# A change to a kernel

A Trainium2 kernel in raw Bass. Each change is traced through the code before it is run; then its result is given, and at the end why.

## The inputs

From the reference program:

~~~python
D_MODEL = 1024
BATCH = 1
SEQ = 256
DEPTH = 2
HEAD_DIM = 64
A_HEADS = 8
A_KV = 2
B_HEADS = 8
B_KV = 2
C_HEADS = 16
D_FF = 2816
GRID_W = 64
Q_BLOCK = 128
WINDOW = 128
NA_KH = 8
NA_KW = 16
ROPE_THETA = 10000.0
EPS = 1e-6
EVEN_IN = (A_HEADS + 2 * A_KV + B_HEADS + 2 * B_KV) * HEAD_DIM
EVEN_OUT = (A_HEADS + B_HEADS) * HEAD_DIM
ODD_IN = 3 * C_HEADS * HEAD_DIM
ODD_OUT = C_HEADS * HEAD_DIM
NEG_INF = -1e30
DEPTH_2 = 1
N_META = 16
BLK = 128
META_BLK = BLK
MLA_HEADS = 6
MLA_Q_RANK = 256
MLA_KV_RANK = 128
MLA_NOPE = 64
MLA_ROPE = 32
MLA_V = 64
DIFF_HEADS = 4
DIFF_QK = 32
DIFF_V = 2 * DIFF_QK
SWA_HEADS = 6
SWA_KV_HEADS = 2
SWA_HD = 64
REL_BUCKETS = 32
REL_MAX_DIST = 128
N_BIAS_HEADS = DIFF_HEADS + SWA_HEADS
D_FF_2 = -(-(8 * D_MODEL) // (3 * 256)) * 256
NEG_INF_2 = -1e30
D_IN = sum(IN_WIDTHS)
IN_OFFSETS = tuple(sum(IN_WIDTHS[:i + 1]) for i in range(len(IN_WIDTHS) - 1))
D_MIX = MLA_HEADS * MLA_V + DIFF_HEADS * DIFF_V + SWA_HEADS * SWA_HD
def setup_inputs(seed=0):
    out = dict(first_inputs(seed))
    for name, value in second_inputs(seed + 1).items():
        if name != "x":
            out[name + "_2"] = value
    return out
def setup_inputs(seed=0):
    import zlib
    import numpy as np
    out = dict(_drawn_inputs(seed))
    spreads = {}
    factors = {'a_q_norm': 5.744,
     'a_k_norm': 6.304,
     'b_sink': 8.0,
     'c_rel_bias': 2.761,
     'attn_norm_2': 3.943,
     'mla_q_norm_2': 8.0,
     'mla_kv_norm_2': 8.0,
     'diff_lambda_2': 64.0,
     'diff_subln_2': 39.177,
     'swa_sinks_2': 43.236,
     'ffn_norm_2': 4.041,
     'final_norm_2': 8.119}
    for name, (base, spread) in spreads.items():
        noise = np.random.default_rng([zlib.crc32(name.encode()), seed]).standard_normal(out[name].shape)
        drawn = base * np.exp(spread * noise) if base else spread * noise
        out[name] = __import__('jax').numpy.asarray(drawn.astype(out[name].dtype))
    for name, factor in factors.items():
        out[name] = (out[name] * factor).astype(out[name].dtype)
    return out
~~~

## The kernel

This version passes the check below. Parts that the changes do not touch are left out, as marked.

~~~python
import math
from contextlib import ExitStack
import numpy as np
import concourse.bass as bass
from concourse import mybir
F32 = mybir.dt.float32
F32R = mybir.dt.float32r
ACT = mybir.ActivationFunctionType
ALU = mybir.AluOpType
AX = mybir.AxisListType
P = 128
D = 1024
SEQ = 256
TT = SEQ // P
KT = D // P
FF = 2816
FT = FF // P
RING = 6
BLK = 1024
# ... lines 20 to 22 left out
GRID_W = 64
ROWS = SEQ // GRID_W
KH, KW = 8, 16
META = 16
KEYS2 = SEQ + META
KEY_AT = (0, P + META)
META_AT = P
SEEN = (P + META, KEYS2)
# ... lines 31 to 33 left out
N_BIAS = 10
REACH = KEYS2 - 1
NB_DIST = REACH + SEQ + 1
# ... lines 37 to 89 left out
        "ident": np.eye(P), "cos1": tiles(c1), "sin1": tiles(s1),
# ... lines 91 to 149 left out
        at = [h in z for z in SWA_PAIRS].index(True)
# ... lines 151 to 160 left out
N_PB = 4
# ... lines 162 to 184 left out
def turn_bank(un):
    return un.t % 2
def diff_bank(pair):
    return 2 + BANK_NO["turned", pair] % 2
# ... lines 189 to 196 stand in the diff
        out += [2 * 416 if kind == "second" and 6 <= i < 10 else BLK for i in range(n)]
    return out
def build(nc, a, out):
    ctx = ExitStack()
    with ctx:
        def sb(name, shape, dt=F32):
            return ctx.enter_context(nc.sbuf_tensor("sb_" + name, shape, dt))
        def sem(name):
            return ctx.enter_context(nc.semaphore(name))
        w_raw = sb("w_raw", [P, RING, BLK])
        w_hi = sb("w_hi", [P, RING, BLK], F32R)
        w_lo = sb("w_lo", [P, RING, BLK], F32R)
# ... lines 209 to 223 left out
        gain_rows = sb("gain_rows", [9 * KT, P])[:, :]
# ... lines 225 to 237 left out
        dist_dram = nc.dram_tensor("dist_dram", [N_BIAS, 2, NB_DIST], F32, kind="Internal").ap()
        near_dram = nc.dram_tensor("near_dram", [16, GRID_W, 2 * ROWS - 1, GRID_W], F32, kind="Internal").ap()
        far_dram = nc.dram_tensor("far_dram", [N_BIAS, SEQ, KEYS2], F32, kind="Internal").ap()
        gu = ctx.enter_context(nc.psum_tensor("gu", [P, 2, 2, 512], F32))
# ... lines 242 to 247 left out
        ident = const_of("ident")
# ... lines 249 to 265 left out
        x_rows = bias_t[:, :, :, :].rearrange("p b t c -> p (b t c)")[:, 0:TT * D].rearrange("p (t c) -> p t c", t=TT)
# ... lines 267 to 301 left out
        q_gain_col, q_gain_swap = small[:, 448:449], small[:, 449:450]
        cq_gain_col, ckv_gain_col = small[:, 456:458], small[:, 458:459]
        r_square, r_scale = small[:, 452:454], small[:, 454:456]
        k_gain, sub_gain = head_gain[:, 0:HD], head_gain[:, HD:2 * HD]
        loaded = [sem(f"loaded{i}") for i in range(RING)]
# ... lines 307 to 313 stand in the diff
        inner_squares, inner_added = sem("inner_squares"), sem("inner_added")
        row_squares = sem("row_squares")
        sums_added, sums_made, mean_ready = sem("sums_added"), sem("sums_made"), sem("mean_ready")
        last_squares, last_gained, low_ready, high_ready, low_stored = (
            sem("last_squares"), sem("last_gained"), sem("low_ready"), sem("high_ready"), sem("low_stored"))
        rows_made, rows_copied, x_scaled = sem("rows_made"), sem("rows_copied"), sem("x_scaled")
        k_turned, k_copied, chunk_ready = sem("k_turned"), sem("k_copied"), sem("chunk_ready")
        latent_scaled, rot_copied, diff_scaled, diff_turned = sem("latent_scaled"), sem("rot_copied"), sem("diff_scaled"), sem("diff_turned")
        rot_half, w_qb_loaded = sem("rot_half"), sem("w_qb_loaded")
        meta_squares, meta_rstd, meta_xn_ready, meta_turned = sem("meta_squares"), sem("meta_rstd"), sem("meta_xn_ready"), sem("meta_turned")
        meta_hi, meta_split, out_squares, out_rstd = sem("meta_hi"), sem("meta_split"), sem("out_squares"), sem("out_rstd")
        half_copied, gu_summed, tanh_done, gated_ready = sem("half_copied"), sem("gu_summed"), sem("tanh_done"), sem("gated_ready")
        hidden_ready, hidden_hi, hidden_split = sem("hidden_ready"), sem("hidden_hi"), sem("hidden_split")
        y_first, dve_step, y_bank = sem("y_first"), sem("dve_step"), sem("y_bank")
        proj_ready, head_sums, head_rstd, prep_done = sem("proj_ready"), sem("head_sums"), sem("head_rstd"), sem("prep_done")
        meta_ready, job_done, job_copied = sem("meta_ready"), sem("job_done"), sem("job_copied")
        meta_exchanged, tile_out = sem("meta_exchanged"), sem("tile_out")
        scores_ready, max_ready, exp_ready = sem("scores_ready"), sem("max_ready"), sem("exp_ready")
        probs_ready, probs_turned, probs_t_ready = sem("probs_ready"), sem("probs_turned"), sem("probs_t_ready")
        pv_done, out_hi, out_split = sem("pv_done"), sem("out_hi"), sem("out_split")
        last_gain_loaded = sem("last_gain_loaded")
        q_table_loaded, even_row_made, even_row_copied = sem("q_table_loaded"), sem("even_row_made"), sem("even_row_copied")
        raw_copied, swapped, q_half, q_ready = sem("raw_copied"), sem("swapped"), sem("q_half"), sem("q_ready")
        keys_squared = sem("keys_squared")
        qk_ready, odd_row_made, odd_row_copied = sem("qk_ready"), sem("odd_row_made"), sem("odd_row_copied")
        near_gathered, near_loaded, near_masked, near_stored = sem("near_gathered"), sem("near_loaded"), sem("near_masked"), sem("near_stored")
        lam_sums, lam_exp, dist_done, dist_ready = sem("lam_sums"), sem("lam_exp"), sem("dist_done"), sem("dist_ready")
        tables_ready, diff_hi, diff_split = sem("tables_ready"), sem("diff_hi"), sem("diff_split")
        row_made, row_copied, scaled = sem("row_made"), sem("row_copied"), sem("scaled")
        expanded, ident_loaded = sem("expanded"), sem("ident_loaded")
        diff_copied, latent_made = sem("diff_copied"), sem("latent_made")
        latent_copied, latent_loaded = sem("latent_copied"), sem("latent_loaded")
        NORMS = [0, 1, 2, 3, 4, 5, 7, 8]
        INDEX = {j: i for i, j in enumerate(NORMS)}
# ... lines 348 to 361 left out
        MIX = {
# ... lines 363 to 370 left out
        META_PROB = {un.u: j % 2 for j, units in enumerate(SECOND_PAIRS) for un in units if not un.diff}
# ... lines 372 to 378 left out
        def score_cols(un, t):
            at = t * SEQ if un.u < SECOND_U[0].u else t * SEEN[0]
            return slice(at, at + width_of(un, t))
# ... lines 382 to 384 left out
        def _(sp):
            def load(n, slot, src, width):
                if not isinstance(n, int) or n >= RING:
                    sp.wait_ge(lo_done, n - RING + 1)
                dst = w_raw[:, slot, 0:width[0] * width[1]].rearrange("p (k c) -> p k c", k=width[0])
                sp.dma_start(dst, src).then_inc(loaded[slot], 16)
            def ffn_loads(n0, gate, up, down):
                gate_v = gate.rearrange("(k p) f -> p k f", p=P)
                up_v = up.rearrange("(k p) f -> p k f", p=P)
                down_v = down.rearrange("(f p) d -> f p d", p=P)
                def columns(n, slot, f):
                    load(n, slot % RING, gate_v[:, :, bass.ds(f * P, P)], (KT, P))
                    load(n + 1, (slot + 1) % RING, up_v[:, :, bass.ds(f * P, P)], (KT, P))
# ... lines 398 to 404 stand in the diff
                    columns(4, 4, 2)
                    rows(6, 6, 0)
                    columns(7, 7, 3)
                    rows(9, 9, 1)
                    first = 1
                with sp.Fori(first, FT // 2 - 1) as i:
                    n = i * 6 + (n0 + 4)
                    columns(n, n0 + 4, i * 2 + 2)
                    rows(n + 2, n0 + 6, i * 2)
                    columns(n + 3, n0 + 7, i * 2 + 3)
                    rows(n + 5, n0 + 9, i * 2 + 1)
# ... lines 416 to 423 stand in the diff
                if step[0] == "mix":
                    w_in, groups, w_out, _, _ = MIX[step[2]]
                    n = FIRST[step[1]]
                    w_in_v = w_in.rearrange("(k p) c -> p k c", p=P)
# ... lines 428 to 435 left out
                    if step[2] == "second":
# ... lines 437 to 448 left out
                        for h0, h1 in SWA_PAIRS:
                            if h1 - h0 == 1:
                                load(n, n % RING, w_in_v[:, :, IN2_SQ + HD * h0:IN2_SQ + HD * h0 + P], (KT, P))
                            else:
                                sp.wait_ge(lo_done, n - RING + 1)
                                dst = w_raw[:, n % RING, :].rearrange("p (k c) -> p k c", k=KT)
                                for i, h in enumerate((h0, h1)):
                                    c0 = IN2_SQ + HD * h
                                    sp.dma_start(dst[:, :, HD * i:HD * i + HD], w_in_v[:, :, c0:c0 + HD]).then_inc(loaded[n % RING], 16)
# ... lines 458 to 470 left out
            sp.wait_ge(xn_ready, 1)
            sp.dma_start(out[0, 0:P, :], xn[:, 0, :]).then_inc(stored, 16)
            sp.wait_ge(high_ready, 1)
            sp.dma_start(out[0, P:2 * P, 512:1024], xn[:, 1, 512:1024]).then_inc(stored, 16)
            sp.wait_ge(stored, 16 * 2)
            sp.wait_ge(low_stored, 16)
        @block.gpsimd
        def _(pool):
# ... lines 479 to 595 left out
            def expand_biases():
                pool.wait_ge(dist_ready, 1)
                pool.dma_start(dist_dram, dist_bias).then_inc(dist_stored, 16)
                pool.wait_ge(dist_stored, 16)
                for at, key, n in ((KEY_AT[0], 0, P), (KEY_AT[1], P, P), (META_AT, -META, META)):
                    table_at = 0 if at == META_AT else NB_DIST
                    src = bass.AP(dist_dram.tensor, table_at + REACH + key, [[2 * NB_DIST, N_BIAS], [-1, SEQ], [1, n]])
                    pool.dma_start(far_dram[:, :, at:at + n], src).then_inc(expanded, 16)
            def near_table():
                pool.wait_ge(x_updated, 4 * INDEX[2] + 4)
                n_rows = 2 * ROWS - 1
                for r in range(n_rows):
                    src = bass.AP(a["c_rel_bias"].tensor, (KH - ROWS + r) * 31 + KW - 1, [[15 * 31, 16], [-1, GRID_W], [1, GRID_W]])
                    pool.dma_start(near_dram[:, :, r, :], src).then_inc(near_gathered, 16)
# ... lines 610 to 625 left out
            def query_tables():
                pool.wait_ge(x_turned, 4)
                pool.wait_ge(row_squares, TT)
                pool.dma_start(q_turned, a["const"][:, N_CONST:N_CONST + N_TURNED]).then_inc(q_table_loaded, 16)
            def load_constants():
                pool.dma_start(const[:, P:], a["const"][:, P:N_CONST]).then_inc(consts_loaded, 16)
                for dst, src in [(k_gain, a["a_k_norm"][0]), (sub_gain, a["diff_subln_2"][0]),
                                 (sinks[:, 0:8], a["b_sink"][0]), (sinks[:, 8:14], a["swa_sinks_2"][0]),
                                 (lam_in, a["diff_lambda_2"][0].rearrange("a b -> (a b)"))]:
                    pool.dma_start(dst, src[None, :].broadcast_to([P, src.shape[0]])).then_inc(consts_loaded, 16)
                for dst, src in [(meta_x[0:META, :], a["meta_tokens_2"]), (onehot[:, 0:NB_DIST], a["onehot"][:, 0:NB_DIST]),
                                 (far_mask, a["onehot"][0:N_BIAS, NB_DIST:]), (onehot[:, NB_DIST:], a["rel_bias_2"])]:
                    pool.dma_start(dst, src).then_inc(consts_loaded, 16)
                g = a["mla_q_norm_2"][0].rearrange("(k z c) -> k z c", c=1, z=P)
                for dst, src in [(cq_gain_col[:, 0:1], g[0]), (cq_gain_col[:, 1:2], g[1]),
                                 (ckv_gain_col, a["mla_kv_norm_2"][0].rearrange("(z c) -> z c", c=1))]:
                    pool.dma_start(dst, src).then_inc(consts_loaded, 16)
                g = a["a_q_norm"][0].rearrange("(z c) -> z c", c=1)
                for head in range(2):
                    pool.dma_start(q_gain_col[HD * head:HD * head + HD, :], g).then_inc(consts_loaded, 16)
                    for c in range(0, HD, 16):
                        at = HD * head + c
                        pool.dma_start(q_gain_swap[at:at + 16, :], g[c ^ 16:(c ^ 16) + 16, :]).then_inc(consts_loaded, 16)
                pool.dma_start(gain_meta, a["attn_norm_2"][0][None, :].broadcast_to([META, D])).then_inc(consts_loaded, 16)
            def axial_tables():
                pool.wait_ge(consts_loaded, 16 * N_CONSTS)
# ... lines 652 to 661 left out
            def load_biases(b0, n):
                pool.wait_ge(expanded, 16 * 3)
                pool.wait_ge(near_stored, 64)
                for b in range(b0, b0 + n):
                    if b >= N_BT:
                        pool.wait_ge(max_ready, LAST_OF_BIAS[b - N_BT] + 1)
                    for i in range(2):
                        if b < 16:
                            dst = bias_t[GRID_W * i:GRID_W * (i + 1), b % N_BT, :, 0:SEQ]
                            src = bass.AP(near_dram.tensor, (b * GRID_W * (2 * ROWS - 1) + ROWS - 1 - i) * GRID_W,
                                          [[(2 * ROWS - 1) * GRID_W, GRID_W], [-2 * GRID_W, TT], [1, SEQ]])
                        else:
                            dst = bias_t[:, b % N_BT, i, 0:SEEN[i]]
                            head = b - 16 if b < 16 + DIFF_H else DIFF_H + SWA_ORDER[b - 16 - DIFF_H]
                            src = far_dram[head, i * P:(i + 1) * P, 0:SEEN[i]]
                        pool.dma_start(dst, src).then_inc(bias_loaded[b % N_BT], 16)
            nc.gpsimd.memset(minus_half, -0.5)
            nc.gpsimd.memset(ones, 1.0).then_inc(ones_set, 1)
# ... lines 680 to 685 stand in the diff
                if step == ("norm", 0):
                    load_constants()
                    axial_tables()
                    query_tables()
# ... lines 690 to 724 left out
        def _(act):
            def split_hi(n, slot, loads, w=BLK, first=False):
# ... lines 727 to 729 left out
                nc.scalar.activation(w_hi[:, slot, 0:w], w_raw[:, slot, 0:w], ACT.Copy).then_inc(hi_done, 1)
            def split_any(n):
                if n < BLOCKS:
                    split_hi(n, n % RING, loads_of(n), WIDTH_OF[n], n < RING)
            def norm(j):
                i, g = INDEX[j], GAIN_COL[j]
                if j == 0:
                    c = RSTD_COL[0]
                    def squares_of(t):
                        nc.scalar.activation(xn[:, t, :], x_rows[:, t, :], ACT.Square, accum_out=sq_sum[:, c + t:c + t + 1]).then_inc(row_squares, 1)
                    def gained(b):
                        act.wait_ge(x_turned, b + 1)
# ... lines 742 to 757 stand in the diff
                    return
                if j == 1:
                    act.wait_ge(gain_ready, 3)
                for b in range(4):
                    act.wait_ge(x_updated, 4 * i + b + 1)
                    for k in (2 * b, 2 * b + 1):
                        nc.scalar.activation(act_t[:, k, 0:SEQ], x[:, k, :], ACT.Copy, scale=gain_t[:, g + k:g + k + 1]).then_inc(h_hi, 1)
                    nc.scalar.activation(x_sq[:, b, :], x_bank(b), ACT.Square).then_inc(squares, 1)
                if j == 7:
                    g6 = GAIN_COL[INNER]
                    for b in range(4):
                        for c, k in enumerate((2 * b, 2 * b + 1)):
                            ins = nc.scalar.activation(inner_sq[:, b, c * SEQ:(c + 1) * SEQ], x[:, k, :], ACT.Square, scale=gain_t[:, g6 + k:g6 + k + 1])
                        ins.then_inc(inner_squares, 1)
            def meta_square():
                act.wait_ge(consts_loaded, 16 * N_CONSTS)
                c = RSTD_COL[META_NORM]
                nc.scalar.activation(meta_xn[0:META, :], meta_x[0:META, :], ACT.Square, accum_out=sq_sum[0:META, c:c + 1]).then_inc(meta_squares, 1)
            def meta_to_hi():
                act.wait_ge(meta_turned, 1)
                src = y[:, 2, 0:KT * META].rearrange("p (k c) -> p k c", k=KT)
                for d in range(2):
                    ins = nc.scalar.activation(meta_v[:, :, d, d, :], src, ACT.Copy)
                ins.then_inc(meta_hi, 1)
            def final_norm():
# ... lines 783 to 792 left out
                nc.scalar.activation(xn[:, 1, 0:512], xn[:, 1, 0:512], ACT.Copy, scale=rstd[:, c + 1:c + 2]).then_inc(low_ready, 1)
                act.wait_ge(low_ready, 1)
                act.dma_start(out[0, P:2 * P, 0:512], xn[:, 1, 0:512]).then_inc(low_stored, 16)
            def copy_half(n, b, w):
                act.wait_ge(block_used, n + 1)
                nc.scalar.activation(halves[:, b, w, :], gu[:, b, w, SEQ:2 * SEQ], ACT.Copy).then_inc(half_copied, 1)
# ... lines 799 to 801 left out
            def hidden_to_hi(tile, n_free, b, h=None):
# ... lines 803 to 805 left out
                nc.scalar.activation(hid_t[:, b if h is None else h, 0, :], hidden[:, b, :], ACT.Copy).then_inc(hidden_hi, 1)
            def ffn(n0, tile0):
# ... lines 808 to 811 left out
                nc.scalar.activation(rstd_row, y[:, 0, 0:SEQ], ACT.Copy).then_inc(row_copied, 1)
# ... lines 813 to 882 left out
            def finish_unit(un):
                if un.diff:
# ... lines 885 to 887 left out
                    nc.scalar.activation(dst, y[:, 2 + out_bank(un), 0:P].rearrange("p (t c) -> p t c", t=TT), ACT.Copy).then_inc(diff_copied, 1)
# ... lines 889 to 936 left out
            def second_mix(n0):
# ... lines 938 to 962 left out
                for j, pair in enumerate(SECOND_PAIRS):
# ... lines 964 to 981 left out
                    if j == 3:
                        act.wait_ge(k_turned, 3)
                        nc.scalar.activation(kt[:, 2, :], gu[:, 1, 1, 0:KEYS2], ACT.Copy).then_inc(k_copied, 1)
# ... lines 985 to 994 left out
                    if j == 6:
                        for i in range(2):
                            act.wait_ge(diff_turned, i + 1)
                            nc.scalar.activation(out_pair("second", 3 + i)[:, 0:SEQ], y[:, diff_bank(i), 0:SEQ], ACT.Copy).then_inc(diff_hi, 1)
# ... lines 999 to 1018 left out
            def even_mix(n0):
# ... lines 1020 to 1030 left out
                nc.scalar.activation(row6, y[:, 0, 0:SEQ], ACT.Copy).then_inc(even_row_copied, 1)
# ... lines 1032 to 1049 left out
                def keys(i):
                    act.wait_ge(job_done, i + 1)
                    act.wait_ge(dist_stored, 16)
                    at = 2 - 2 * i
                    nc.scalar.activation(kt[:, at:at + 2, 0:SEQ], gu[:, 1, 1, :].rearrange("p (a c) -> p a c", a=2), ACT.Copy).then_inc(job_copied, 1)
# ... lines 1055 to 1082 left out
            def mix(kind, n0):
# ... lines 1084 to 1089 left out
                _, groups, _, units, g0 = MIX[kind]
# ... lines 1091 to 1093 left out
                for j, (c0, w) in enumerate(groups):
# ... lines 1095 to 1101 left out
                    for t in range(TT):
                        ins = nc.scalar.activation(wcol(t, to, w), gu[:, j % 2, t, 0:w], ACT.Copy, scale=over_rms[t])
                    ins.then_inc(proj_ready, 1)
                    if kind == "odd" and j == 0:
                        act.wait_ge(odd_row_made, 1)
                        nc.scalar.activation(row6, y[:, 0, 0:SEQ], ACT.Copy).then_inc(odd_row_copied, 1)
                n = odd_attention(n)
                for k in range(KT - 3):
                    split_any(n)
                    n += 1
            WIDTH_OF = widths()
# ... lines 1113 to 1122 stand in the diff
                if step[0] == "norm":
                    norm(step[1])
                    if step[1] > 0:
                        for n in range(BLOCKS_BEFORE[INDEX[step[1]]] + AHEAD - 2, BLOCKS_BEFORE[INDEX[step[1]]] + AHEAD):
# ... lines 1127 to 1131 left out
            final_norm()
        @block.vector
        def _(dve):
# ... lines 1135 to 1139 left out
            def split_lo(n, slot, w=BLK):
                dve.wait_ge(hi_done, n + 1)
                nc.vector.tensor_tensor(w_lo[:, slot, 0:w], w_raw[:, slot, 0:w], w_hi[:, slot, 0:w].bitcast(F32),
                                        ALU.subtract).then_inc(lo_done, 1)
            def split_any(n):
                if n < BLOCKS:
                    split_lo(n, n % RING, WIDTH_OF[n])
# ... lines 1147 to 1155 left out
            def to_x(version, b, scale):
                if version == 0:
                    dve.wait_ge(x_turned, b + 1)
                    ins = nc.vector.tensor_copy(x_bank(b), y[:, b, :])
                else:
# ... lines 1161 to 1164 left out
                    src = mixed({2: "even", 5: "odd", 7: "second"}.get(version, "ffn"), b)
                    if version == 7 and b == 0:
                        dve.wait_ge(x_scaled, 2)
                    ins = nc.vector.scalar_tensor_tensor(out=x_bank(b), in0=src, scalar=scale, in1=x_bank(b), op0=ALU.mult, op1=ALU.add)
                ins.then_inc(x_updated, 1)
            def to_lo(j, b):
                i, g = INDEX[j], GAIN_COL[j]
                for k in (2 * b, 2 * b + 1):
                    dve.wait_ge(h_hi, 8 * i + k + 1)
                    nc.vector.scalar_tensor_tensor(out=act_t[:, k, SEQ:], in0=x[:, k, :], scalar=gain_t[:, g + k:g + k + 1],
                                                   in1=act_t[:, k, 0:SEQ].bitcast(F32), op0=ALU.mult, op1=ALU.subtract).then_inc(h_split, 1)
            def opening_lo(b):
                for e in range(2):
                    k = 2 * b + e
                    dve.wait_ge(h_hi, 2 * b + 2)
# ... lines 1180 to 1194 stand in the diff
                to_lo(j, 0)
                to_x(i, 2, scale)
                to_lo(j, 1)
                to_x(i, 3, scale)
# ... lines 1199 to 1219 left out
            def inner_scale(ks):
                dve.wait_ge(rows_copied, 1)
                g = GAIN_COL[INNER]
                for k in ks:
# ... lines 1224 to 1231 left out
            def meta_to_lo():
                dve.wait_ge(meta_hi, 1)
                src = y[:, 2, 0:KT * META].rearrange("p (k c) -> p k c", k=KT)
                for d in range(2):
                    ins = nc.vector.tensor_tensor(meta_v[:, :, d, 1 - d, :], src, meta_v[:, :, d, d, :].bitcast(F32), ALU.subtract)
                ins.then_inc(meta_split, 1)
            def final_norm():
# ... lines 1239 to 1243 left out
                for h in range(2):
                    cols = slice(h * 512, (h + 1) * 512)
                    dve.wait_ge(last_squares, h + 1)
                    nc.vector.tensor_tensor(xn[:, 1, cols], y[:, 2 + h, :], gain_last[:, cols], ALU.mult).then_inc(last_gained, 1)
# ... lines 1248 to 1265 left out
            def hidden_to_lo(tile, b, h=None):
                dve.wait_ge(hidden_hi, tile + 1)
                h = b if h is None else h
                nc.vector.tensor_tensor(hid_t[:, h, 1, :], hidden[:, b, :], hid_t[:, h, 0, :].bitcast(F32),
                                        ALU.subtract).then_inc(hidden_split, 1)
# ... lines 1271 to 1492 left out
            def scores(un):
# ... lines 1494 to 1500 left out
                src = gu[:, un.u % 2, 0, :]
# ... lines 1502 to 1544 left out
            def pair_lo(un):
                dve.wait_ge(out_hi, PAIR_NO[un.u] + 1)
                dst = out_of(un)
                nc.vector.tensor_tensor(dst[:, SEQ:], y[:, 2 + out_bank(un), 0:SEQ], dst[:, 0:SEQ].bitcast(F32),
                                        ALU.subtract).then_inc(out_split, 1)
# ... lines 1550 to 1594 left out
            def diff_lo(i):
                dve.wait_ge(diff_hi, i + 1)
                dst = out_pair("second", 3 + i)
                nc.vector.tensor_tensor(dst[:, SEQ:], y[:, diff_bank(i), 0:SEQ], dst[:, 0:SEQ].bitcast(F32),
                                        ALU.subtract).then_inc(diff_split, 1)
            def sinks_lambda_distances():
                dve.wait_ge(consts_loaded, 16 * N_CONSTS)
# ... lines 1602 to 1610 left out
            def finish_lambda():
                dve.wait_ge(lam_exp, 1)
                chain(nc.vector.tensor_tensor(lam, lam_e[:, 1:2], lam_e[:, 0:1], ALU.subtract))
                chain(nc.vector.tensor_scalar(lam, lam, -LAM_INIT, None, ALU.add))
            def mix(kind, n0):
                _, groups, _, units, _ = MIX[kind]
# ... lines 1617 to 1637 left out
            for step in PLAN:
                if step[0] in ("ffn", "mix"):
                    next_n = FIRST[step[1] + (2 if step[0] == "mix" else 1)] + AHEAD if step[1] < 10 else BLOCKS
                if step[0] == "norm":
# ... lines 1642 to 1645 left out
                    if j == 0:
                        for n in range(2, AHEAD - 1):
                            split_lo(n, n)
                        for b in range(4):
                            to_x(0, b, scale)
                        split_lo(AHEAD - 1, AHEAD - 1)
# ... lines 1652 to 1663 left out
            final_norm()
        @block.tensor
        def _(pe):
            def busy(n):
                for _ in range(n):
                    nc.tensor.matmul(gu[:, 1, 0, 0:P], ones, ones, start=True, stop=True)
            def first_transposes():
# ... lines 1671 to 1683 stand in the diff
                nc.tensor.transpose(y[:, 3, 0:9 * KT], gain_rows[:, :], ident[0:9 * KT, 0:9 * KT]).then_inc(gain_turned, 1)
            def column_sums(j):
                pe.wait_ge(sums_added, INDEX[j])
                if j == 7:
# ... lines 1688 to 1693 left out
            def first_tile(n, j):
                i = INDEX[j]
                for k in range(KT):
                    pe.wait_ge(h_split, 8 * i + k + 1)
                    for w in range(2):
                        s = (n + w) % RING
                        if k == 0:
                            pe.wait_ge(lo_done, n + w + 1)
                        cols = slice(k * P, (k + 1) * P)
                        parts = [(w_hi, 2 * SEQ), (w_lo, SEQ)]
                        if k == KT - 1:
                            parts.reverse()
                        for q, (part, width) in enumerate(parts):
                            ins = nc.tensor.matmul(gu[:, 0, w, 0:width], part[:, s, cols], act_t[:, k, 0:width],
                                                   start=(k == 0 and q == 0), stop=(k == KT - 1 and q == 1))
# ... lines 1709 to 1732 stand in the diff
                    pe.wait_ge(lo_done, n + w + 1)
                    if not isinstance(tile, int) or tile >= 2:
                        pe.wait_ge(gu_summed, tile * 2 + (w - 3))
                    for k in range(KT):
                        if between and (w, k) == (at, KT - 2):
                            between()
                        cols = slice(k * P, (k + 1) * P)
                        parts = [(w_hi, 2 * SEQ), (w_lo, SEQ)]
                        if k == KT - 1:
                            parts.reverse()
                        for i, (part, width) in enumerate(parts):
                            ins = nc.tensor.matmul(gu[:, b, w, 0:width], part[:, s, cols], act_t[:, k, 0:width],
                                                   start=(k == 0 and i == 0), stop=(k == KT - 1 and i == 1))
                    ins.then_inc(block_used, 1)
            def cols_block(n, slot, rhs_hi, rhs_lo, first):
                s = slot % RING
                pe.wait_ge(lo_done, n + 1)
                for b in range(4):
                    for c in range(2):
                        cols = slice((2 * b + c) * P, (2 * b + c + 1) * P)
                        for i, (part, rhs) in enumerate(((w_hi, rhs_hi), (w_hi, rhs_lo), (w_lo, rhs_hi))):
                            ins = nc.tensor.matmul(y[:, b, c * SEQ:(c + 1) * SEQ], part[:, s, cols], rhs,
# ... lines 1755 to 1763 left out
            def half_block(n, kind, at, banks):
# ... lines 1765 to 1767 left out
                pe.wait_ge(lo_done, n + at + 1)
                for b in banks:
                    for c in range(2):
                        cols = slice((2 * b + c) * P, (2 * b + c + 1) * P)
                        for i, (part, rhs) in enumerate(((w_hi, z[:, 0:SEQ]), (w_hi, z[:, SEQ:]), (w_lo, z[:, 0:SEQ]))):
                            ins = nc.tensor.matmul(mixed(kind, b)[:, c * SEQ:(c + 1) * SEQ], part[:, s, cols], rhs,
# ... lines 1774 to 1776 left out
            def last_cols(n, parts, order, done, kind="ffn"):
                waited = []
                for f, b in order:
                    rhs_hi, rhs_lo = parts[f]
                    s = (n + f) % RING
                    if f not in waited:
                        done(f)
                        pe.wait_ge(lo_done, n + f + 1)
                        waited.append(f)
                    last = f == len(parts) - 1
                    for c in range(2):
                        cols = slice((2 * b + c) * P, (2 * b + c + 1) * P)
                        for i, (part, rhs) in enumerate(((w_hi, rhs_hi), (w_hi, rhs_lo), (w_lo, rhs_hi))):
                            ins = nc.tensor.matmul(mixed(kind, b)[:, c * SEQ:(c + 1) * SEQ], part[:, s, cols], rhs,
# ... lines 1791 to 1795 left out
            def last_rows(n, parts, done):
                for t in range(TT):
                    tok = slice(t * P, (t + 1) * P)
                    for f, (lhs_hi, lhs_lo) in enumerate(parts):
                        s = (n + f) % RING
                        if t == 0:
                            done(f)
                            pe.wait_ge(lo_done, n + f + 1)
# ... lines 1804 to 1816 left out
            def rows_block(n, slot, lhs_hi, lhs_lo):
                s = slot % RING
                pe.wait_ge(lo_done, n + 1)
# ... lines 1820 to 1885 left out
            def project(kind, n0, j):
                _, groups, _, _, g0 = MIX[kind]
# ... lines 1888 to 1946 left out
            def second_chunk(c, n0):
# ... lines 1948 to 1958 left out
                for k in range(KT):
                    cols = slice(k * P, (k + 1) * P)
# ... lines 1961 to 1997 left out
            def second_turn(j):
# ... lines 1999 to 2004 left out
                for t in range(TT):
                    if units[0].diff:
                        src = prob[:, units[0].u % N_PB, t, META_AT:META_AT + META]
                        dst = y[0:META, 1 - turn_bank(units[0]), t * P:(t + 1) * P]
                    else:
                        both = meta_prob[:, META_PROB[units[0].u], :, :, :].rearrange("p h t c -> p (h t c)")
                        src = both[:, t * META:(t + 3) * META]
# ... lines 2012 to 2081 left out
            def odd_chunk(c, n0):
# ... lines 2083 to 2089 left out
                for k in range(KT):
                    cols = slice(k * P, (k + 1) * P)
# ... lines 2092 to 2186 left out
            def even_query(c, n0, between=None):
# ... lines 2188 to 2192 left out
                for k in range(KT):
                    if between and k == KT // 2:
                        between()
                    cols = slice(k * P, (k + 1) * P)
# ... lines 2197 to 2360 left out
            def distance_biases():
                pe.wait_ge(consts_loaded, 16 * N_CONSTS)
                pe.wait_ge(x_updated, 4 * INDEX[1] + 4)
                for i, (c, w) in enumerate(((0, 512), (512, NB_DIST - 512))):
                    ins = nc.tensor.matmul(y[0:N_BIAS, 3 - 2 * i, 0:w], onehot[:, NB_DIST:], onehot[:, c:c + w], start=True, stop=True)
                ins.then_inc(dist_done, 1)
            def meta_transposes():
                pe.wait_ge(meta_xn_ready, 1)
                for k in range(KT):
                    ins = nc.tensor.transpose(y[:, 2, k * META:(k + 1) * META], meta_xn[0:META, k * P:(k + 1) * P], ident[0:META, 0:META])
                ins.then_inc(meta_turned, 1)
            def mix(kind, n0, j):
# ... lines 2373 to 2379 left out
                n = n0 + {"even": 12, "odd": 24, "second": IN2_BLOCKS}[kind]
                order = OUT_ORDER[kind]
                for i in range(KT - 2):
                    half_block(n, kind, i, (2, 3))
                last = [out_pair(kind, k) for k in order[KT - 2:]]
# ... lines 2385 to 2393 stand in the diff
                if step[0] == "ffn":
                    ffn(FIRST[step[1]], FT * step[2], j)
                if step[0] == "mix":
                    mix(step[2], FIRST[step[1]], j)
_INS = ["x", "ffn1_norm", "ffn1_w_gate", "ffn1_w_up", "ffn1_w_down", "mix_norm", "ffn2_norm", "ffn2_w_gate",
        "ffn2_w_up", "ffn2_w_down", "even_w_in", "a_q_norm", "a_k_norm", "b_sink", "even_w_out", "odd_w_qkv",
        "c_rel_bias", "odd_w_out", "final_norm", "meta_tokens_2", "rel_bias_2", "attn_norm_2", "w_in_2",
        "mla_q_norm_2", "mla_w_qb_2", "mla_kv_norm_2", "mla_w_kvb_2", "diff_lambda_2", "diff_subln_2",
        "swa_sinks_2", "w_out_2", "ffn_norm_2", "w_gate_2", "w_up_2", "w_down_2", "final_norm_2"]
# ... lines 2403 to 2416 left out
~~~

## The check

Each version is built for the chip and then run in the instruction-level simulator with its race detector on. The run must end, and the outputs must be finite and agree with the reference within bounds. A version can fail by a data race, a semaphore race, a deadlock, NaN or inf, wrong values, a read of memory that it has not written, or a refusal by the build. The simulator fills memory that was never written with NaN and refuses most reads of bytes that still belong to an earlier tile.

## Change 1, to the kernel above

~~~diff
--- before.py
+++ after.py
@@ -189,8 +189,10 @@
 def width_of(un, t):
     return SEQ if un.u < len(EVEN_U) + len(ODD_U) else SEEN[t]
 IN_HALVES = [FIRST[8] + CHUNK_BLOCK[c] for c in (2, 3)]
+PARTS = 4
+PART = BLK // PARTS
 def loads_of(n):
-    return n // RING + 1 + sum(z <= n and z % RING == n % RING for z in IN_HALVES)
+    return n // RING + (n % RING >= 2) + sum(z <= n and z % RING == n % RING for z in IN_HALVES)
 def widths():
     out = []
     for kind, n in STEPS:
@@ -307,7 +309,10 @@
         gain_rows_loaded, gain_turned, gain_ready = sem("gain_rows_loaded"), sem("gain_turned"), sem("gain_ready")
         gains_loaded, ones_set = sem("gains_loaded"), sem("ones_set")
         bias_loaded = [sem(f"bias_loaded{i}") for i in range(N_BT)]
-        x_loaded, consts_loaded, stored, dist_stored = sem("x_loaded"), sem("consts_loaded"), sem("stored"), sem("dist_stored")
+        x_loaded = [sem(f"x_loaded{c}") for c in range(PARTS)]
+        part_loaded = [[sem(f"part_loaded{w}_{c}") for c in range(PARTS)] for w in range(2)]
+        part_hi, part_lo = sem("part_hi"), sem("part_lo")
+        consts_loaded, stored, dist_stored = sem("consts_loaded"), sem("stored"), sem("dist_stored")
         hi_done, lo_done, block_used = sem("hi_done"), sem("lo_done"), sem("block_used")
         squares, pool_step, rstd_ready, xn_ready = sem("squares"), sem("pool_step"), sem("rstd_ready"), sem("xn_ready")
         x_turned, h_hi, h_split, x_updated = sem("x_turned"), sem("h_hi"), sem("h_split"), sem("x_updated")
@@ -398,7 +403,16 @@
                 def rows(n, slot, f):
                     src = down[bass.ds(f * P, P), :].rearrange("p (k c) -> p k c", k=1)
                     load(n, slot % RING, src, (1, D))
-                columns(n0, n0, 0)
+                if n0 == 0:
+                    x_v = a["x"][0].rearrange("(t p) d -> p t d", p=P)
+                    for c in range(PARTS):
+                        cols = slice(c * PART, (c + 1) * PART)
+                        sp.dma_start(x_rows[:, :, cols], x_v[:, :, cols]).then_inc(x_loaded[c], 16)
+                        for w, src in enumerate((gate_v, up_v)):
+                            dst = w_raw[:, w, cols].rearrange("p (k c) -> p k c", c=P)
+                            sp.dma_start(dst, src[:, 2 * c:2 * c + 2, 0:P]).then_inc(part_loaded[w][c], 16)
+                else:
+                    columns(n0, n0, 0)
                 columns(n0 + 2, n0 + 2, 1)
                 first = 0
                 if n0 == 0:
@@ -416,8 +430,6 @@
                 n = n0 + 3 * FT
                 for f in (2, 1):
                     rows(n - f, n - f, FT - f)
-            for t in range(TT):
-                sp.dma_start(x_rows[:, t, :], a["x"][0, t * P:(t + 1) * P, :]).then_inc(x_loaded, 16)
             for step in PLAN:
                 if step[0] == "ffn":
                     ffn_loads(FIRST[step[1]], *FFN_W[step[2]])
@@ -680,6 +692,10 @@
             chain(nc.gpsimd.memset(meta_t[:, KT * 4 * META:].bitcast(F32), 0.0))
             chain(nc.gpsimd.memset(prob_t[:, :, 2 * SEQ:], 0.0))
             chain(nc.gpsimd.memset(mwork[MROWS:P, M_DV:M_DV + 2 * P], 0.0))
+            for at, name in ((1, "mix_norm"), (2, "ffn2_norm")):
+                pool.dma_start(gain_rows[2 * KT * at:2 * KT * (at + 1), :], a[name].rearrange("l (k p) -> (l k) p", p=P)).then_inc(gains_loaded, 16)
+            for at, src in ((6, a["final_norm"]), (7, a["ffn_norm_2"][0]), (8, a["attn_norm_2"][0])):
+                pool.dma_start(gain_rows[KT * at:KT * (at + 1), :], src.rearrange("(k p) -> k p", p=P)).then_inc(gains_loaded, 16)
             for step in PLAN:
                 if step[0] == "norm":
                     norm_rstd(step[1])
@@ -742,16 +758,19 @@
                         for e in range(2):
                             k = 2 * b + e
                             nc.scalar.activation(act_t[:, k, 0:SEQ], y[:, b, e * SEQ:(e + 1) * SEQ], ACT.Copy, scale=gain_t[:, g + k:g + k + 1]).then_inc(h_hi, 1)
+                    def part_to_hi(w, c):
+                        act.wait_ge(part_loaded[w][c], 16)
+                        cols = slice(c * PART, (c + 1) * PART)
+                        nc.scalar.activation(w_hi[:, w, cols], w_raw[:, w, cols], ACT.Copy).then_inc(part_hi if c < PARTS - 1 else hi_done, 1)
                     act.wait_ge(gain_ready, 1)
-                    gained(0)
-                    gained(1)
-                    split_any(0)
-                    split_any(1)
-                    gained(2)
-                    gained(3)
+                    for c in range(PARTS):
+                        gained(c)
+                        part_to_hi(0, c)
+                        part_to_hi(1, c)
                     for n in range(2, AHEAD - 1):
                         split_any(n)
-                    act.wait_ge(x_loaded, 16 * TT)
+                    for c in range(PARTS):
+                        act.wait_ge(x_loaded[c], 16)
                     for t in range(TT):
                         squares_of(t)
                     split_any(AHEAD - 1)
@@ -1113,10 +1132,6 @@
             meta_v = meta_t[:, 0:KT * 4 * META].rearrange("p (k d s c) -> p k d s c", k=KT, d=2, s=2)
             act.dma_start(const[:, 0:P], a["const"][:, 0:P]).then_inc(ident_loaded, 16)
             act.dma_start(gain_rows[0:2 * KT, :], a["ffn1_norm"].rearrange("l (k p) -> (l k) p", p=P)).then_inc(gain_rows_loaded, 16)
-            for at, name in ((1, "mix_norm"), (2, "ffn2_norm")):
-                act.dma_start(gain_rows[2 * KT * at:2 * KT * (at + 1), :], a[name].rearrange("l (k p) -> (l k) p", p=P)).then_inc(gains_loaded, 16)
-            for at, src in ((6, a["final_norm"]), (7, a["ffn_norm_2"][0]), (8, a["attn_norm_2"][0])):
-                act.dma_start(gain_rows[KT * at:KT * (at + 1), :], src.rearrange("(k p) -> k p", p=P)).then_inc(gains_loaded, 16)
             act.wait_ge(ones_set, 1)
             nc.scalar.activation(small[:, 223:224], ones[:, 0:1], ACT.Copy)
             for step in PLAN:
@@ -1180,15 +1195,21 @@
                     nc.vector.scalar_tensor_tensor(out=act_t[:, k, SEQ:], in0=y[:, b, e * SEQ:(e + 1) * SEQ],
                                                    scalar=gain_t[:, GAIN_COL[0] + k:GAIN_COL[0] + k + 1],
                                                    in1=act_t[:, k, 0:SEQ].bitcast(F32), op0=ALU.mult, op1=ALU.subtract).then_inc(h_split, 1)
+            def part_to_lo(w, c):
+                if c < PARTS - 1:
+                    dve.wait_ge(part_hi, 2 * c + w + 1)
+                else:
+                    dve.wait_ge(hi_done, w + 1)
+                cols = slice(c * PART, (c + 1) * PART)
+                nc.vector.tensor_tensor(w_lo[:, w, cols], w_raw[:, w, cols], w_hi[:, w, cols].bitcast(F32),
+                                        ALU.subtract).then_inc(part_lo if c < PARTS - 1 else lo_done, 1)
             def boundary(j, scale):
                 i = INDEX[j]
                 if j == 0:
-                    opening_lo(0)
-                    opening_lo(1)
-                    split_lo(0, 0)
-                    opening_lo(2)
-                    opening_lo(3)
-                    split_lo(1, 1)
+                    for c in range(PARTS):
+                        opening_lo(c)
+                        part_to_lo(0, c)
+                        part_to_lo(1, c)
                     return
                 to_x(i, 0, scale)
                 to_x(i, 1, scale)
@@ -1671,13 +1692,13 @@
                 pe.wait_ge(ident_loaded, 16)
                 pe.wait_ge(gain_rows_loaded, 16)
                 nc.tensor.transpose(gu[:, 1, 1, 0:2 * KT], gain_rows[0:2 * KT, :], ident[0:2 * KT, 0:2 * KT]).then_inc(gain_turned, 1)
-                pe.wait_ge(x_loaded, 16 * TT)
-                for b in range(4):
-                    for c in range(2):
-                        k = 2 * b + c
-                        for t in range(TT):
-                            ins = nc.tensor.transpose(y[:, b, c * SEQ + t * P:c * SEQ + (t + 1) * P], x_rows[:, t, k * P:(k + 1) * P], ident)
-                    ins.then_inc(x_turned, 1)
+            def turn_x(b):
+                pe.wait_ge(x_loaded[b], 16)
+                for c in range(2):
+                    k = 2 * b + c
+                    for t in range(TT):
+                        ins = nc.tensor.transpose(y[:, b, c * SEQ + t * P:c * SEQ + (t + 1) * P], x_rows[:, t, k * P:(k + 1) * P], ident)
+                ins.then_inc(x_turned, 1)
             def other_gains():
                 pe.wait_ge(gains_loaded, 16 * 5)
                 pe.wait_ge(x_updated, 4)
@@ -1709,24 +1730,30 @@
                         if k == KT - 1:
                             ins.then_inc(block_used, 1)
             def opening_tile():
-                def high(w, ks):
-                    pe.wait_ge(hi_done, w + 1)
-                    for k in ks:
+                def high(w, c):
+                    if c < PARTS - 1:
+                        pe.wait_ge(part_hi, 2 * c + w + 1)
+                    else:
+                        pe.wait_ge(hi_done, w + 1)
+                    for k in (2 * c, 2 * c + 1):
                         pe.wait_ge(h_split, k + 1)
                         nc.tensor.matmul(gu[:, 0, w, :], w_hi[:, w, k * P:(k + 1) * P], act_t[:, k, :], start=(k == 0), stop=False)
-                def low(w, ks):
-                    pe.wait_ge(lo_done, w + 1)
-                    for k in ks:
+                def low(w, c):
+                    if c < PARTS - 1:
+                        pe.wait_ge(part_lo, 2 * c + w + 1)
+                    else:
+                        pe.wait_ge(lo_done, w + 1)
+                    for k in (2 * c, 2 * c + 1):
                         ins = nc.tensor.matmul(gu[:, 0, w, 0:SEQ], w_lo[:, w, k * P:(k + 1) * P], act_t[:, k, 0:SEQ], start=False, stop=(k == KT - 1))
-                    if k == KT - 1:
+                    if c == PARTS - 1:
                         ins.then_inc(block_used, 1)
-                high(0, range(0, 4))
-                low(0, range(0, 4))
-                high(1, range(0, 4))
-                high(0, range(4, KT))
-                high(1, range(4, KT))
-                low(0, range(4, KT))
-                low(1, range(0, KT))
+                for c in range(PARTS):
+                    high(0, c)
+                    high(1, c)
+                    if c + 2 < PARTS:
+                        turn_x(c + 2)
+                    low(0, c)
+                    low(1, c)
             def gate_up(n, slot, tile, b, between=None, at=0):
                 for w in range(2):
                     s = (slot + w) % RING
@@ -2385,9 +2412,11 @@
                 last_cols(n + KT - 2, [(z[:, 0:SEQ], z[:, SEQ:]) for z in last],
                           [(f, b) for b in range(4) for f in range(2)], lambda f: out_ready(kind, KT - 2 + f), kind)
             pe.wait_ge(ones_set, 1)
-            busy(14)
+            busy(5)
             first_transposes()
-            busy(6)
+            turn_x(0)
+            busy(4)
+            turn_x(1)
             for step in PLAN:
                 if step[0] == "norm":
                     j = step[1]
~~~

### Trace

1. Hunks in order.
- `loads_of` drops one load for slots 0 and 1; `PARTS = 4` and `PART = 256` are new.
- `x_loaded` becomes four semaphores. Eight `part_loaded`, plus `part_hi` and `part_lo`, are new.
- SP loads x and blocks 0 and 1 in column quarters, into `x_rows` and `w_raw[:, 0:2]`. The old x load goes away.
- Pool issues the five gain DMAs into `gain_rows` rows 16 to 71; ACT's copies of them go.
- ACT interleaves `gained(c)` with `part_to_hi`, and waits on all four `x_loaded`.
- DVE interleaves `opening_lo(c)` with `part_to_lo`.
- PE splits the x transposes into `turn_x(b)`, writing y bank b, and reorders `opening_tile` over `gu[:, 0, 0:2]`. The `busy` counts change.

2. Shapes of the new DMAs. For c = 0, `x_rows[:, :, 0:256]` is [128, 2, 256] and `x_v` gives the same. `w_raw[:, w, 0:256]` with `c=P` gives [128, 2, 128], and `src[:, 0:2, 0:P]` matches. For c = 3 the columns are 768:1024 and k = 6, 7, which is where the former layout `p (k c)` puts them. Both sides are F32 and innermost runs are contiguous, so these operands are legal on SP.

3. Do the load counts still fit? Slots 0 and 1 get nothing on `loaded` from blocks 0 and 1. Block 6 is the first `loaded[0]` increment, and `loads_of(6)` = 1 + 0 = 1. Block 7 gives 1, block 2 gives 0 + 1 = 1, block 8 gives 1 + 1 = 2, block 12 gives 2 + 0 = 2. All agree before the extra halves, which the sum adds as before. The loop bodies that pass `loads` into `split_hi` are left out. The `IN_HALVES` term falls before step 10's feed-forward, so counts there cannot be a bare division. Whether they are built from `loads_of` is not printed; this stays a residual risk.

4. Could a DMA semaphore be met early? Each `x_loaded[c]` and `part_loaded[w][c]` receives one DMA of 16 and is awaited at 16. The Trainium skill's DMA page warns about several in-flight DMAs on one semaphore when a partial count is awaited; here the full value comes from one DMA. `gains_loaded` collects 2 + 3 = 5 DMAs and is awaited at `16 * 5`, the full total.

5. ACT values. Trips: c = 0 increments `part_hi` to 1 (w = 0) and 2 (w = 1); c = 1 gives 3, 4; c = 2 gives 5, 6. For c = 3 `hi_done` becomes 1 then 2. The readers use `2 * c + w + 1`: c = 0 gives 1, 2; c = 2 gives 5, 6; and `hi_done` at w + 1 for the last. Then `split_any(2)` gives `hi_done` 3, matching `split_lo(2, 2)` with its wait for 3. Both names are raised by ACT alone, so no wait can be met by another engine's increment.

6. DVE values. `part_to_lo` runs in the same (c, w) order, so `part_lo` is 1 to 6 and `lo_done` 1, 2 at c = 3. PE's `low` waits for 2c + w + 1, then w + 1. The w_raw reads on DVE are ordered after the DMA through ACT's wait on `part_loaded` and then `part_hi` or `hi_done`.

7. Is slot 0 reused too soon? `rows(6, 6, 0)` waits `lo_done` at 1. That increment belongs to `part_to_lo(0, 3)`, issued after the three earlier parts of w = 0 on the strict-FIFO VectorE queue, and it waited on the ACT reads. Slot 1's block 7 waits `lo_done` 2, likewise. For w_hi, `block_used` reaches 1 at `low(0, 3)`, after every `high(0, ·)` and `low(0, ·)`; the skill's TensorE page says matmuls complete in program order. It reaches 2 at `low(1, 3)`.

8. Does the interleaving close a cycle? PE issues turn 0 and turn 1 before the plan. `high(0, 0)` needs `part_hi` 1 and `h_split` 1, 2. ACT's `gained(0)` needs `x_turned` 1 and `gain_ready` 1, and the gain transpose was issued before. DVE's `opening_lo(0)` needs `h_hi` 2. So `high(0, 0)` and `high(1, 0)` run, then `turn_x(2)` raises `x_turned` to 3. At c = 1 the highs need x_turned 2 and ACT's parts of c = 1, which stand before `gained(2)` on ACT. Then `turn_x(3)` gives 4. At c = 2 and 3 nothing more is turned, and `gained(3)` finds 4. SP issues all twelve quarter loads before any wait. The chain advances.

9. Does anything between the first turns and `opening_tile` on PE want `x_turned` at 4? The printed plan branch on PE sets `j` for a norm; the lines inside `ffn` are left out. `other_gains` waits `x_updated` 4, which needs all turns and DVE past its boundary. It would hang only if called before `opening_tile`, but the former DVE boundary also needed nothing from it, and that placement would have hung before too: DVE's `split_lo(2, 2)` and following precede `to_x`, not the other way round. Correction: that ordering alone does not prove the placement. What does is that old `to_x` calls came after splits yet did not need the opening matmuls, so the call's place stays unseen; the name and its y bank 3 target suggest a later `between` hook.

10. PSUM. `high` starts each of banks `gu[:, 0, 0]` and `gu[:, 0, 1]` once, with k = 0 over all 512 columns. The skill's PSUM page says that first write clears bits, and per bank, so interleaving two banks and y transposes, which write other banks, does no harm. `low` adds to columns 0:256, whose bits are set. Each of 8 k terms contributes hi·hi, hi·lo and lo·hi, as before. On y, PE writes bank b + 2 while ACT and DVE may read b + 1; `opening_lo(b)` waits `h_hi` 2b + 2, so ACT has left bank b. `busy(4)` writes `gu[:, 1, 0]`, while the gain transpose sits in `gu[:, 1, 1]`.

11. Who overwrites x_rows? It aliases bias_t. `query_tables` waits `x_turned` 4 and `row_squares` 2, so both PE and ACT reads are finished. `load_biases` waits on far later steps. ACT's squares wait all four `x_loaded`.

12. Pool's gain DMAs: rows 16:32, 32:48, 48:56, 56:64, 64:72, covering what the 72-row transpose reads along with rows 0:16 from ACT. They have no wait, but `gain_rows` is its own tensor and these rows are unwritten before. The first gain transpose reads only rows 0:16, disjoint. Pool's later waits are not needed by these.

13. Build matters. Thirteen more semaphores join a printed list of somewhat under 150, against the 256 on the core, of which some are reserved. A left-out user of `x_loaded` as a single semaphore would break, but every printed use is converted. No SBUF or PSUM tensor grows.

14. Weighing: no printed line gives a fault. The riskiest new access is SP's overwrite of slot 0 after quarter-wise reads, closed by `lo_done` being raised only for c = 3. What remains uncertain is the unseen load counts and the place of `other_gains`. The forecast is a pass.

Verdict before the run: it passes the check (chance of passing: 82 in 100).

### Result

The version read memory that it had not written, or went out of bounds.

~~~text
RuntimeError: Attempt to read data for sbuf tensor sb_small (id: 22) accessed memory that's uninitialized
~~~

## Trying a fix

The message says that an instruction read bytes of `sb_small` that nothing had written; it gives neither columns nor reader. In ACT's `norm`, the `j == 0` branch sets `c = RSTD_COL[0]`, and the nested `squares_of` reads that `c` when called, for `sq_sum[:, c + t:c + t + 1]`. The change adds `for c in range(PARTS):` twice in the same function, before the calls. Both loops leave `c` at 3, so the two sums go to `sq_sum` columns 3 and 4. `row_squares` still reaches `TT`, and the reader of the columns at `RSTD_COL[0]`, likely the left-out `norm_rstd`, finds them unwritten; `sq_sum` likely lies in `small`. The column needs a name that no loop rebinds. Renaming it cures both loops at once. The other printed new loops rebind no name that a printed nested function takes from outside.

~~~diff
--- before.py
+++ after.py
@@ -751,7 +751,7 @@
                 i, g = INDEX[j], GAIN_COL[j]
                 if j == 0:
-                    c = RSTD_COL[0]
+                    sum_col = RSTD_COL[0]
                     def squares_of(t):
-                        nc.scalar.activation(xn[:, t, :], x_rows[:, t, :], ACT.Square, accum_out=sq_sum[:, c + t:c + t + 1]).then_inc(row_squares, 1)
+                        nc.scalar.activation(xn[:, t, :], x_rows[:, t, :], ACT.Square, accum_out=sq_sum[:, sum_col + t:sum_col + t + 1]).then_inc(row_squares, 1)
                     def gained(b):
                         act.wait_ge(x_turned, b + 1)
~~~

With `sum_col` untouched by the loops, both accumulator outputs land at `RSTD_COL[0]` and the next column, as before the change. The whole branch is printed, and nothing else in it uses the old value of `c`. No count, wait or space total moves. The remaining risk is a second fault hidden behind this one: load counts in left-out ACT loops, or the place of `other_gains`. The counts traced on printed lines agree, so a pass is likely. Chance of passing: 88 in 100.

The patched version passed the check.

The pass confirms that the captured `c` was the fault; `sum_col` cures it, adds no order and keeps all of the change. The reader stayed a guess at left-out lines, marked as likely. "finds them unwritten" is too strong: `RSTD_COL[0]` is not printed, and with a value of 2 or 4 one of its two columns would be written. No run tested a hunk alone, and the patched version was not run on a chip.

## Why change 1 failed

The deciding rule is Python's: a nested function looks up its enclosing variable when it is called, not when it is defined. Before the change, nothing in the `j == 0` branch bound `c` again, so the late lookup was harmless.

A chip would be harmed too (not run): the norm would likely take leftover SBUF bytes as a sum of squares. No semaphore can repair a wrong address.

The trace in hindsight. The hole is between steps 5 and 11. Step 5 counted the `part_hi` and `hi_done` increments of ACT's new loop, and step 11 called on `row_squares` 2 and "ACT's squares wait all four `x_loaded`". Both checked when instructions run, never where `accum_out=sq_sum[:, c + t:c + t + 1]` points. A hand run of the call, with the loops before it, gives 3 + 0 and 3 + 1.

Step 14's claim that "no printed line gives a fault" is therefore false, and it ranked the wrong access as riskiest. Step 9's argument about `other_gains` proved nothing about its place, as it partly admitted; the patched version leaves that code as it is. Its sentence that a call before `opening_tile` "would have hung before too" is false on the printed lines: the old code issued all the turns in `first_transposes`, and DVE's `to_x` calls needed no opening matmul. Only the change moves turns 2 and 3 into `opening_tile`. The count of thirteen added semaphores in step 13 and the load counts worked out in step 3 hold.

To carry over. When a change adds a loop or any other assignment inside a function that also holds nested helpers, check whether it rebinds a name those helpers read when called later, and recompute every operand and count that uses the name, not only the semaphore values.
